# Output stage: second-half normalisation, gain and residual add reworked across the scalar, vector and GpSimd engines

A Trainium2 kernel in raw Bass, reviewed for correctness before it was run.

## The reference

~~~python
import jax, jax.numpy as jnp
from jax import lax
import numpy as np
D_MODEL = 1024
BATCH = 1
SEQ = 128
DEPTH = 2
DEC_BATCH = 1
DEC_SEQ = 1024
PAST_LEN = 128
GRID_W = 64
N_EVEN = (DEPTH + 1) // 2
N_ODD = DEPTH // 2
EPS = 1e-6
W_A = D_MODEL
H_A = 8
BW_A = W_A // H_A
CONV_W = 4
LRU_C = 8.0
W_B = D_MODEL
G_B = 8
GW_B = W_B // G_B
IN_E = 2 * W_A + 2 * W_B
OUT_E = W_A + W_B
H_C = 8
DK_C = D_MODEL // H_C
DV_C = 2 * D_MODEL // H_C
QK_C = H_C * DK_C
W_C = H_C * DV_C
IN_O = 2 * QK_C + 3 * W_C + 4 * H_C
CHUNK = 128
kernel_name = 'hybrid_rglru_fourier_mlstm_step'
def rms_norm(x, g):
    xf = x.astype(jnp.float32)
    y = xf * lax.rsqrt(jnp.mean(xf * xf, axis=-1, keepdims=True) + EPS)
    return (y * g.astype(jnp.float32)).astype(x.dtype)
def ada_mod(cond, w, b):
    m = jax.nn.silu(cond) @ w + b
    return jnp.split(m[:, None, :], 3, axis=-1)
def centred_dwconv(x, w, b):
    y = lax.conv_general_dilated(
        x, w[:, None, :].astype(x.dtype), window_strides=(1,),
        padding=[(CONV_W // 2, CONV_W - 1 - CONV_W // 2)],
        dimension_numbers=('NWC', 'WIO', 'NWC'), feature_group_count=x.shape[-1])
    return y + b
def block_diag(x, w):
    bsz, L, _ = x.shape
    nb, bi, bo = w.shape
    return jnp.einsum('blhi,hij->blhj', x.reshape(bsz, L, nb, bi), w).reshape(bsz, L, nb * bo)
def _lin_combine(e1, e2):
    a1, b1 = e1
    a2, b2 = e2
    return a1 * a2, a2 * b1 + b2
def rglru(x, w_r, b_r, w_i, b_i, lam, h0):
    r = jax.nn.sigmoid(block_diag(x, w_r) + b_r)
    i = jax.nn.sigmoid(block_diag(x, w_i) + b_i)
    log_a = -LRU_C * r * jax.nn.softplus(-lam)
    a = jnp.exp(log_a)
    u = jnp.sqrt(-jnp.expm1(2.0 * log_a)) * (i * x)
    u = u.at[:, 0].add(a[:, 0] * h0)
    _, h = lax.associative_scan(_lin_combine, (a, u), axis=1)
    return h, h[:, -1]
def mixer_ab(h, h0, w_in, conv_w, conv_b, w_r, b_r, w_i, b_i, lam, w_four, b_four, w_out):
    f32 = jnp.float32
    bsz, L, _ = h.shape
    proj = h @ w_in
    xa, za, xb, zb = jnp.split(proj, [W_A, 2 * W_A, 2 * W_A + W_B], axis=-1)
    xa = centred_dwconv(xa, conv_w, conv_b).astype(f32)
    ya = 0.0
    finals = []
    for d in range(2):
        xd = jnp.flip(xa, 1) if d else xa
        hd, hT = rglru(xd, w_r[d].astype(f32), b_r[d].astype(f32), w_i[d].astype(f32),
                       b_i[d].astype(f32), lam[d].astype(f32), h0[:, d].astype(f32))
        ya = ya + (jnp.flip(hd, 1) if d else hd)
        finals.append(hT)
    xg = xb.astype(f32).reshape(bsz, L, G_B, GW_B)
    fr = jnp.fft.fft2(xg, axes=(1, 3), norm='ortho').real
    yb = jnp.einsum('blgi,gij->blgj', fr, w_four.astype(f32)).reshape(bsz, L, W_B) + b_four.astype(f32)
    y = jnp.concatenate([ya.astype(h.dtype) * jax.nn.silu(za),
                         yb.astype(h.dtype) * jax.nn.silu(zb)], axis=-1)
    return y @ w_out, jnp.stack(finals, axis=1)
def mlstm_chunkwise(q, k, v, i_pre, f_pre, C0, n0, m0):
    bsz, L = q.shape[:2]
    nc = L // CHUNK
    def chunks(t):
        t = t.reshape((bsz, nc, CHUNK) + t.shape[2:])
        return jnp.moveaxis(t, (1, 3), (0, 2))
    mask = jnp.tril(jnp.ones((CHUNK, CHUNK), dtype=bool))
    def step(carry, xs):
        C, n, m = carry
        qc, kc, vc, ic, lfc = xs
        b = jnp.cumsum(lfc, axis=-1)
        dmat = jnp.where(mask, b[..., :, None] - b[..., None, :] + ic[..., None, :], -jnp.inf)
        m_inter = b + m[..., None]
        m_row = jnp.maximum(m_inter, jnp.max(dmat, axis=-1))
        s = jnp.einsum('bhtd,bhsd->bhts', qc, kc) * jnp.exp(dmat - m_row[..., None])
        w_inter = jnp.exp(m_inter - m_row)
        num = (jnp.einsum('bhts,bhsv->bhtv', s, vc)
               + w_inter[..., None] * jnp.einsum('bhtd,bhdv->bhtv', qc, C))
        den = jnp.sum(s, axis=-1) + w_inter * jnp.einsum('bhtd,bhd->bht', qc, n)
        hc = num / jnp.maximum(jnp.abs(den), jnp.exp(-m_row))[..., None]
        b_end = b[..., -1]
        g = b_end[..., None] - b + ic
        m_new = jnp.maximum(b_end + m, jnp.max(g, axis=-1))
        wk = jnp.exp(g - m_new[..., None])
        decay = jnp.exp(b_end + m - m_new)
        C_new = decay[..., None, None] * C + jnp.einsum('bhs,bhsd,bhsv->bhdv', wk, kc, vc)
        n_new = decay[..., None] * n + jnp.einsum('bhs,bhsd->bhd', wk, kc)
        return (C_new, n_new, m_new), hc
    xs = (chunks(q), chunks(k), chunks(v), chunks(i_pre), chunks(jax.nn.log_sigmoid(f_pre)))
    (C, n, m), h = lax.scan(step, (C0, n0, m0), xs)
    h = jnp.transpose(h, (1, 0, 3, 2, 4)).reshape(bsz, L, H_C * DV_C)
    return h, C, n, m
def mixer_c(h, C0, n0, m0, w_in, b_if, w_out):
    f32 = jnp.float32
    bsz, L, _ = h.shape
    proj = h @ w_in
    q, k, v, o, z, gp = jnp.split(
        proj, [QK_C, 2 * QK_C, 2 * QK_C + W_C, 2 * QK_C + 2 * W_C, 2 * QK_C + 3 * W_C], axis=-1)
    q = q.astype(f32).reshape(bsz, L, H_C, DK_C) * (DK_C ** -0.5)
    k = k.astype(f32).reshape(bsz, L, H_C, DK_C)
    v = v.astype(f32).reshape(bsz, L, H_C, DV_C)
    gp = gp.astype(f32).reshape(bsz, L, 2, 2, H_C) + b_if.astype(f32)
    hsum = 0.0
    Cs, ns, ms = [], [], []
    for d in range(2):
        fl = (lambda t: jnp.flip(t, 1)) if d else (lambda t: t)
        hd, Cd, nd, md = mlstm_chunkwise(fl(q), fl(k), fl(v), fl(gp[:, :, d, 0]), fl(gp[:, :, d, 1]),
                                         C0[:, d].astype(f32), n0[:, d].astype(f32), m0[:, d].astype(f32))
        hsum = hsum + fl(hd)
        Cs.append(Cd)
        ns.append(nd)
        ms.append(md)
    y = jax.nn.sigmoid(o) * hsum.astype(h.dtype) * jax.nn.silu(z)
    return y @ w_out, jnp.stack(Cs, axis=1), jnp.stack(ns, axis=1), jnp.stack(ms, axis=1)
def run_trunk(x, cond, lru0, C0, n0, m0, w_mod, b_mod, g_pre, g_post, ab, cw):
    lru_f, C_f, n_f, m_f = [], [], [], []
    for l in range(DEPTH):
        shift, scale, gate = ada_mod(cond, w_mod[l], b_mod[l])
        h = rms_norm(x, g_pre[l]) * (1.0 + scale) + shift
        if l % 2 == 0:
            e = l // 2
            y, s = mixer_ab(h, lru0[:, e], *[p[e] for p in ab])
            lru_f.append(s)
        else:
            j = l // 2
            y, Cj, nj, mj = mixer_c(h, C0[:, j], n0[:, j], m0[:, j], *[p[j] for p in cw])
            C_f.append(Cj)
            n_f.append(nj)
            m_f.append(mj)
        x = x + gate * rms_norm(y, g_post[l])
    return x, jnp.stack(lru_f, 1), jnp.stack(C_f, 1), jnp.stack(n_f, 1), jnp.stack(m_f, 1)
def setup_inputs(seed: int = 0) -> dict:
    key = jax.random.key(seed)
    ks = jax.random.split(key, 32)
    f32 = jnp.float32
    def nrm(k, shape, s):
        return jax.random.normal(k, shape, f32) * s
    u = jax.random.uniform(ks[0], (N_EVEN, 2, W_A), f32, 0.9, 0.999)
    a = u ** (1.0 / LRU_C)
    lru_lambda = jnp.log(a) - jnp.log1p(-a)
    b_if = jnp.concatenate([nrm(ks[1], (N_ODD, 2, 1, H_C), 0.1),
                            3.0 + 3.0 * jax.random.uniform(ks[2], (N_ODD, 2, 1, H_C), f32)], axis=2)
    return {
        'x_prompt': nrm(ks[3], (BATCH, SEQ, D_MODEL), 1.0),
        'x_sample': nrm(ks[4], (DEC_BATCH, DEC_SEQ, D_MODEL), 1.0),
        'c': nrm(ks[5], (DEC_BATCH, D_MODEL), 1.0),
        'state_lru': nrm(ks[6], (DEC_BATCH, N_EVEN, 2, W_A), 0.5),
        'state_mlstm_C': nrm(ks[7], (DEC_BATCH, N_ODD, 2, H_C, DK_C, DV_C), 0.05),
        'state_mlstm_n': nrm(ks[8], (DEC_BATCH, N_ODD, 2, H_C, DK_C), 0.5),
        'state_mlstm_m': jax.random.uniform(ks[9], (DEC_BATCH, N_ODD, 2, H_C), f32, 0.0, 2.0),
        'c_ctx': nrm(ks[10], (D_MODEL,), 1.0),
        'w_mod': nrm(ks[11], (DEPTH, D_MODEL, 3 * D_MODEL), 0.5 * D_MODEL ** -0.5),
        'b_mod': nrm(ks[12], (DEPTH, 3 * D_MODEL), 0.02),
        'g_pre': 1.0 + nrm(ks[13], (DEPTH, D_MODEL), 0.02),
        'g_post': 1.0 + nrm(ks[14], (DEPTH, D_MODEL), 0.02),
        'w_in_e': nrm(ks[15], (N_EVEN, D_MODEL, IN_E), D_MODEL ** -0.5),
        'conv_w': nrm(ks[16], (N_EVEN, CONV_W, W_A), CONV_W ** -0.5),
        'conv_b': nrm(ks[17], (N_EVEN, W_A), 0.02),
        'w_rg': nrm(ks[18], (N_EVEN, 2, H_A, BW_A, BW_A), BW_A ** -0.5),
        'b_rg': nrm(ks[19], (N_EVEN, 2, W_A), 0.02),
        'w_ig': nrm(ks[20], (N_EVEN, 2, H_A, BW_A, BW_A), BW_A ** -0.5),
        'b_ig': nrm(ks[21], (N_EVEN, 2, W_A), 0.02),
        'lru_lambda': lru_lambda,
        'w_four': nrm(ks[22], (N_EVEN, G_B, GW_B, GW_B), GW_B ** -0.5),
        'b_four': nrm(ks[23], (N_EVEN, W_B), 0.02),
        'w_out_e': nrm(ks[24], (N_EVEN, OUT_E, D_MODEL), OUT_E ** -0.5),
        'w_in_o': nrm(ks[25], (N_ODD, D_MODEL, IN_O), D_MODEL ** -0.5),
        'b_if': b_if,
        'w_out_o': nrm(ks[26], (N_ODD, W_C, D_MODEL), W_C ** -0.5),
    }
def reference(x_prompt, x_sample, c, state_lru, state_mlstm_C, state_mlstm_n, state_mlstm_m,
              c_ctx, w_mod, b_mod, g_pre, g_post, w_in_e, conv_w, conv_b, w_rg, b_rg, w_ig, b_ig,
              lru_lambda, w_four, b_four, w_out_e, w_in_o, b_if, w_out_o):
    f32 = jnp.float32
    ab = (w_in_e, conv_w, conv_b, w_rg, b_rg, w_ig, b_ig, lru_lambda, w_four, b_four, w_out_e)
    cw = (w_in_o, b_if, w_out_o)
    bp = x_prompt.shape[0]
    cond_ctx = jnp.broadcast_to(c_ctx[None, :], (bp, c_ctx.shape[0]))
    y_prompt, new_lru, new_C, new_n, new_m = run_trunk(
        x_prompt, cond_ctx,
        jnp.zeros((bp, N_EVEN, 2, W_A), f32),
        jnp.zeros((bp, N_ODD, 2, H_C, DK_C, DV_C), f32),
        jnp.zeros((bp, N_ODD, 2, H_C, DK_C), f32),
        jnp.zeros((bp, N_ODD, 2, H_C), f32),
        w_mod, b_mod, g_pre, g_post, ab, cw)
    y_sample, _, _, _, _ = run_trunk(
        x_sample, c, state_lru, state_mlstm_C, state_mlstm_n, state_mlstm_m,
        w_mod, b_mod, g_pre, g_post, ab, cw)
    return (y_prompt, y_sample, new_lru, new_C, new_n, new_m)
_drawn_inputs = setup_inputs
def setup_inputs(seed=0):
    import zlib
    import numpy as np
    out = dict(_drawn_inputs(seed))
    spreads = {}
    factors = {'state_mlstm_C': 8.0,
     'state_mlstm_n': 2.807,
     'state_mlstm_m': 4.761,
     'b_rg': 8.0,
     'b_ig': 6.779,
     'b_four': 6.792}
    for name, (base, spread) in spreads.items():
        noise = np.random.default_rng([zlib.crc32(name.encode()), seed]).standard_normal(out[name].shape)
        drawn = base * np.exp(spread * noise) if base else spread * noise
        out[name] = __import__('jax').numpy.asarray(drawn.astype(out[name].dtype))
    for name, factor in factors.items():
        out[name] = (out[name] * factor).astype(out[name].dtype)
    return out
~~~

## The kernel before

This version passed the check below.

Parts that the change does not touch are left out, as marked.

~~~python
import numpy as np
import concourse.bass as bass
from concourse import mybir
F32, F32R = mybir.dt.float32, mybir.dt.float32r
ALU = mybir.AluOpType
ACT = mybir.ActivationFunctionType
ds = bass.ds
P = 128
D = 1024
KC = D // P
NCTX, NLAT = 128, 1024
T = NCTX + NLAT
NT = T // P
NJ, JW = 3, T // 3
H = 8
EPS = 1e-6
GAP = 3
TP = T + GAP
JP = TP // 3
LAT = NCTX + GAP
TAP, CB, HBR, HBI, NEG, POS, H0 = 0, 4, 5, 6, 7, 8, 9
NPRM = 15
# ... lines 23 to 29 left out
def build(nc, a, out):
    sem = nc.alloc_semaphore
    bottom = [(nc.sbuf_base + 31) // 32 * 32]
    def sb(name, shape, dt=F32, at=None):
        at = bottom if at is None else at
        t = nc.alloc_sbuf_tensor_at(name, list(shape), dt, offset=at[0])
        at[0] += (int(np.prod(shape[1:])) * 4 + 31) // 32 * 32
# ... lines 37 to 39 left out
    HHI = sb("h_hi", [P, KC, T], F32R)
    h_lo_at = bottom[0]
    HLO = sb("h_lo", [P, KC, T], F32R)
    WRAW = sb("w_raw", [P, 2, KC * P])
    WHI = sb("w_hi", [P, 2, KC * P], F32R)
    WLO = sb("w_lo", [P, 2, KC * P], F32R)
    IDENT = sb("ident", [P, P])
    AM = sb("mod_scale", [P, 2, KC, 2])
    SH = sb("mod_shift", [P, 2, KC, 2])
    GP = sb("mod_gate", [P, 2, KC, 2])
    SC = sb("cond_silu", [P, 2, KC])
    VT = sb("channel_vectors", [P, 96])
    BM = VT[:, 16:64].rearrange("p (l j) -> p l j", l=2)
    GN = VT[:, 64:96].rearrange("p (g l k) -> p g l k", g=2, l=2)
    PRM = sb("lru_params", [P, KC, NPRM])
    LAM = sb("lru_lambda", [P, 2, KC])
    prm_in = sem("lru_params_loaded")
    EPSB = sb("eps", [P, 1])
    SCP = sb("cond_silu_columns", [P, KC, 32])
# ... lines 59 to 62 left out
    PS = nc.alloc_psum_tensor("psum_groups", [P, 2, 3, 512], F32)
    PX = nc.alloc_psum_tensor("psum_extra", [P, 2, 512], F32)
    gain_dram = nc.dram_tensor("gain_scratch", (2, KC, 2, P), F32).ap()
    y_dram = nc.dram_tensor("y_scratch", (16, P, T), F32).ap()
    x_dram = nc.dram_tensor("x_scratch", (T, D), F32).ap()
    SEGS = ((0, NCTX, 1), (NCTX, T, 0))
# ... lines 69 to 97 left out
    def projected(eng, pair, slot):
        eng.wait_ge(w_used, pair * 2 + slot + 1)
    def project_group(pe, pair, slot, bank, g, hi, lo, k0=0, start=True, stop=True, ready=None, middle=None):
        pe.wait_ge(w_lo, pair * 2 + slot + 1)
        for k in range(KC):
# ... lines 103 to 106 left out
            for m, (w, h) in enumerate(((WHI, hi), (WHI, lo), (WLO, hi))):
                ins = pe.matmul(bank, w[:, slot, k * P:(k + 1) * P], h(k0 + k)[:, g * JW:(g + 1) * JW],
                                start=start and k == 0 and m == 0, stop=stop and k == KC - 1 and m == 2)
        return ins
# ... lines 111 to 114 left out
    def by_bank(ap, w=JW):
        return ap.rearrange("p (j n) -> p j n", n=w)
    mod_then_residual_in = [sem(f"w_mod_then_residual_loaded_{g}") for g in range(NJ)]
    rows_in = [sem(f"x_rows_then_w_out_loaded_{k}") for k in range(KC)]
    normed, modulated, h_hi, h_lo = sem("x_normed"), sem("h_modulated"), sem("h_hi_ready"), sem("h_lo_ready")
# ... lines 120 to 127 left out
    Y_BASE = ((32, 16, 16, 16), (16, 0, 0, 0))
    yo_hi, yo_lo, y_used = sem("y_tile_hi_ready"), sem("y_tile_lo_ready"), sem("y_tile_used")
    wo_hi, wo_lo, first_lo = sem("w_out_hi_ready"), sem("w_out_lo_ready"), sem("first_operands_lo_ready")
    half_out, mean_ready, square_sum = sem("first_half_out_ready"), sem("first_half_means"), sem("second_half_square_sums")
    y_std, y_rstd, scaled = sem("y_std_ready"), sem("y_rstd_ready"), sem("out_normed")
    x_pool, x_ready, x_out = sem("x_first_half_ready"), sem("x_second_half_ready"), sem("x_stored")
    gain_turned, gain_rows, gain_in = sem("gain_turned"), sem("gain_rows_ready"), sem("gain_stored_then_spread")
    x_sum, x_std, x_rstd = sem("x_square_sums"), sem("x_std_ready"), sem("x_rstd_ready")
    x_scaled, x_turned = sem("x_scaled_by_rows"), sem("x_turned_to_channels")
    h_arg, h2_hi, h2_lo = sem("h_in_psum"), sem("h2_hi_ready"), sem("h2_lo_ready")
    DH = D // 2
    NS = 2 * NT
    EARLY = 2
# ... lines 141 to 144 left out
    WO = [[[sb(f"w_out_{l}_{b}_{c}", [P, 2, 2 * DH], F32R, at=[wo_place(l, b, c)]) for c in range(KC)]
           for b in range(2)] for l in range(2)]
    WORAW = [[[sb(f"w_out_raw_{l}_{b}_{c}", [P, 2 * DH], at=[wo_place(l, b, c) + 4 * D]) for c in range(KC)]
              for b in range(2)] for l in range(2)]
    first_at = [h_at + EARLY * 8 * D]
    YF = sb("y_first", [P, 2, 2, 4, P], F32R, at=list(first_at))
    YFRAW = sb("y_first_raw", [P, 2, 2, 4, P], at=first_at)
# ... lines 152 to 159 left out
    OUTA = sb("out_first_half", [P, NT + 1, DH], at=z)
# ... lines 161 to 163 left out
    YTHI = [sb(f"y_tile_third_hi_{c}", [P, 4, P], F32R, at=[third[c][0]]) for c in range(4)]
    YTLO = [sb(f"y_tile_third_lo_{c}", [P, 4, P], F32R, at=[third[c][1]]) for c in range(4)]
    YTRAW = [sb(f"y_tile_third_raw_{c}", [P, 4, P], at=[third[c][1]]) for c in range(4)]
    XR = sb("x_rows_residual", [P, 2, D], at=z)
    GAIN = sb("gain_rows_latent", [P, D], at=z)
    GAINC = [sb(f"gain_rows_context_{l}", [P, D], at=[(zone, h_at)[l] + 65536]) for l in range(2)]
    OUTB = sb("out_second_half", [P, DH], at=z)
    GROWS = sb("gain_rows", [4 * KC, P], at=z)
    SSA, SSB, SSX, YSTD, XSTD = (sb("rows_" + n, [P, NT], at=z) for n in ("ssa", "ssb", "ssx", "ystd", "xstd"))
    FIRST = [[(0, 0), (1, 0), (0, 1), (1, 1), (2, 0), (2, 1), (0, 2), (1, 2), (2, 2), (0, 3), (1, 3), (2, 3)],
             [(0, 0), (1, 0), (0, 1), (1, 1), (0, 2), (1, 2), (2, 0), (2, 1), (2, 2), (0, 3), (1, 3), (2, 3)]]
    def y_order(l, n, c):
        return FIRST[l].index((n, c)) if n < 3 else 4 * n + c
    def used(eng, l, n, c):
        eng.wait_ge(y_used, 4 * NS * l + y_order(l, n, c) + 1)
    def y_hi_at(l, n, c):
# ... lines 180 to 217 left out
    def wo_load(sp, l, b, c):
        src = (a["w_out_e"], a["w_out_o"])[l][0].rearrange("(k p) n -> p k n", p=P)[:, 2 * c:2 * c + 2, b * DH:(b + 1) * DH]
        sp.dma_start(WORAW[l][b][c][:].rearrange("p (k n) -> p k n", k=2), src).then_inc(rows_in[c], 16)
    def wo_split_hi(act, l, b, c):
# ... lines 222 to 236 left out
    def setup():
        XR = sb("x_rows", [P, NT, D], at=[h_at])
        XN = sb("x_normed", [P, KC, T], at=[h_lo_at])
        z = [zone]
        XT = sb("xT", [P, KC, T], at=z)
        WS = 7
        TMP = sb("norm_tmp", [P, 2, T], at=list(z))
        WM = sb("w_mod_rows", [P, WS, 2 * D], at=z)
        SQ = sb("squares", [P, 2, D], at=z)
        VR = sb("vector_rows", [P, 2, P], at=z)
        MR = sb("mod_rows", [P, 512], at=z)
        MD = sb("mod", [P, 16, 2], at=z)
        SSQ = sb("x_square_sums", [P, NT], at=z)
        STD = sb("x_inverse_std", [P, NT], at=z)
        const_in, vec_in, prm_rows_in = sem("const_loaded"), sem("vectors_loaded"), sem("lru_vectors_loaded")
        x_in = rows_in + [y_in[1][0]]
        wm_in = y_in[0] + mod_then_residual_in
        vec_turned, vec_ready = sem("vectors_turned"), sem("vectors_ready")
        x_turned, xT_dve, xT_act = (sem(s) for s in ("x_turned", "xT_by_dve", "xT_by_act"))
        cond_tanh, cond_ready, zero_ready = sem("cond_tanh"), sem("cond_ready"), sem("zeros_ready")
        x_summed, x_std, x_rstd, x_spread = (sem(s) for s in (
# ... lines 258 to 262 left out
        def on_sync(sp):
            sp.dma_start(IDENT[:], a["ident"]).then_inc(const_in, 16)
            for t in range(NT):
                src = a["x_prompt"][0] if t == 0 else a["x_sample"][0, (t - 1) * P:t * P, :]
                sp.dma_start(XR[:, t, :], src).then_inc(x_in[t], 16)
            for n in range(KC):
                if n >= WS:
# ... lines 270 to 276 left out
        def on_tensor(pe):
# ... lines 278 to 282 left out
            for t in range(NT):
# ... lines 284 to 286 left out
                for k in range(KC):
                    ins = pe.transpose(PS[:, t % 2, k // 4, (k % 4) * P:(k % 4 + 1) * P],
                                       XR[:, t, k * P:(k + 1) * P], IDENT[:])
                ins.then_inc(x_turned, 1)
            turn_vectors(1, 104, (prm_rows_in, 16 * 6))
            pe.wait_ge(x_rstd, 1)
# ... lines 293 to 310 left out
        def on_scalar(act):
            def rows(n, first, src, done):
                act.dma_start(VR[first:first + src.shape[0], n, :], src).then_inc(done, 16)
            def by_row(x):
                return x.rearrange("l (k p) -> (l k) p", p=P)
            def x_copy(t):
                act.wait_ge(x_turned, t + 1)
                act.activation(XT[:, :, t * P:(t + 1) * P],
                               PS[:, 1, 0:2, :].rearrange("p b (k n) -> p (b k) n", n=P), ACT.Copy).then_inc(xT_act, 1)
# ... lines 320 to 328 left out
            for t in range(NT):
# ... lines 330 to 337 left out
                if t >= 2:
                    act.wait_ge(x_summed, t - 1)
                act.activation(SQ[:, t % 2, :], XR[:, t, :], ACT.Square, accum_out=SSQ[:, t:t + 1]).then_inc(x_summed, 1)
                if t % 2 == 0 and t:
                    x_copy(t - 1)
# ... lines 343 to 364 left out
        def on_vector(dve):
# ... lines 366 to 372 left out
            for t in range(0, NT, 2):
                dve.wait_ge(x_turned, t + 1)
                dve.tensor_copy(XT[:, :, t * P:(t + 1) * P],
                                PS[:, 0, 0:2, :].rearrange("p b (k n) -> p (b k) n", n=P)).then_inc(xT_dve, 1)
# ... lines 377 to 421 left out
    GZ = sb("z_silu", [P, T], at=mix_zone)
    ZH = sb("z_half", [P, T], at=mix_zone)
    YT = sb("mixed_y", [P, T], at=mix_zone)
    FIN = sb("lru_final", [P, 2, KC], at=mix_zone)
    CH = sb("channel_dft", [P, 2, P], at=mix_zone)
    TB = sb("token_dft", [P, 8, 2, P], at=mix_zone)
    WF = sb("w_four", [P, 2, P], at=mix_zone)
# ... lines 429 to 431 left out
    XB = sb("xb", [P, T], at=mix_zone)
    xb_out = sem("xb_ready")
    CW = sb("channel_weights", [P, 2, P], at=mix_zone)
    ZT = sb("z_tanh_a", [P, T], at=list(mix_zone))
    split_zone = [mix_zone[0] + 4 * T]
    GWH = sb("gate_weights_hi", [P, 4, P], F32R, at=split_zone)
    GWL = sb("gate_weights_lo", [P, 4, P], F32R, at=split_zone)
    Z = sb("token_major", [P, NT, 2, P], at=mix_zone)
    assert split_zone[0] <= mix_zone[0]
    split_zone = list(mix_zone)
    XCH = sb("xa_convolved_hi", [P, TP + 2], F32R, at=split_zone)
    XCL = sb("xa_convolved_lo", [P, TP + 2], F32R, at=split_zone)
    S = sb("butterfly", [P, 2, 4, 2, P], at=mix_zone)
    M = sb("butterfly_mid", [P, 4, 2, P], at=mix_zone)
    TF = sb("transformed", [P, 8, 2, P], at=mix_zone)
    MD = sb("mod_rest", [P, 32, 2], at=mix_zone)
    MR = sb("mod_rest_rows", [P, 4, 2 * P], at=list(mix_zone))
# ... lines 449 to 451 left out
    def lru():
        z = list(lru_zone)
        XA = sb("xa_padded", [P, TP + 3], at=z)
        LT = sb("lru_softplus", [P, 3, 2 * KC], at=z)
        GW = sb("gate_weights", [P, 4, P], at=z)
        XC = sb("xa_convolved", [P, TP], at=z)
# ... lines 458 to 460 left out
        A = sb("decay", [P, 2, TP], at=z)
        HT = sb("tanh_then_state", [P, 2, TP], at=z)
# ... lines 463 to 561 left out
        def on_scalar(act):
# ... lines 563 to 585 left out
            def block_of(i, first, last=False):
# ... lines 587 to 606 left out
                def decay_squared(d):
                    act.activation(HT[:, d, :], T1[:, d, :], ACT.Tanh, scale=prm(i, POS + 5 * d),
                                   bias=prm(i, POS + 5 * d)).then_inc(r_tanh, 1)
                    act.wait_ge(r_tanh, i * 4 + 2 + 2 * d)
                    act.activation(T1[:, d, :], A[:, d, :], ACT.Square).then_inc(squared, 1)
                gate_i_out(0)
                gate_r_out(0)
# ... lines 614 to 641 left out
        def on_vector(dve):
# ... lines 643 to 712 left out
            LINKS = ch.n - before
# ... lines 714 to 719 left out
    def fourier():
        WM = sb("w_mod_rest", [P, KC, D], at=[zone])
# ... lines 722 to 730 left out
        dve_chain = sem("fourier_dve_chain")
        half = 1.0 / np.sqrt(2.0)
        def on_sync(sp):
            def w_mod_columns(q):
# ... lines 735 to 786 left out
        def on_tensor(pe):
            pe.wait_ge(table_in, 48)
            def channel_weights(m, slot):
# ... lines 790 to 795 left out
                ins.then_inc(cw_done, 1)
            def to_tokens(first, last, bank, done):
                for t in range(first, last):
                    ins = pe.matmul(bank(t - first), XB[:, t * P:(t + 1) * P], CW[:].rearrange("p a n -> p (a n)"),
                                    start=True, stop=True, skip_group_check=True)
                ins.then_inc(done, 1)
            def token_transform(i):
                pe.wait_ge(tf_ready, i + 1)
# ... lines 804 to 886 left out
        def on_vector(dve):
# ... lines 888 to 890 left out
            def eight_points(i):
# ... lines 892 to 903 left out
                ch.link(tt(TF[:, 6, 1], M[:, 2, 1], M[:, 3, 0], add))
                ch.link(dve.tensor_scalar(odd[:, 1::2], odd[:, 1::2], float(half), None, ALU.mult))
                tt(S[:, 0, 0:2, 0], odd[:, 1::2, 0], odd[:, 1::2, 1], add)
                tt(S[:, 0, 0:2, 1], odd[:, 1::2, 1], odd[:, 1::2, 0], sub)
# ... lines 908 to 968 left out
    def outputs(l, next_tiles):
        SEQ = 4 * KC
        def bank(n):
            return PS[:, 0, n % 3, :]
        def turned_at(t):
# ... lines 974 to 976 left out
        def h_cols(x, t):
            return x[:, :, t * P:(t + 1) * P]
        def out_half(t):
            return OUTA[:, t + 1, :]
        def gain(t):
            return GAINC[l] if t == 0 else GAIN
        def products(pe, n, k):
            b, c = n // NT, k // 4
            if k % 4 == 0:
                y_split(pe, l, n, c)
            y_hi, y_lo = y_hi_at(l, n, c)[:, k % 4, :], y_lo_at(l, n, c)[:, k % 4, :]
            w = [WO[l][b][k // 2][:, part, k % 2 * DH:(k % 2 + 1) * DH] for part in range(2)]
            for m, (y, part) in enumerate(((y_hi, 0), (y_lo, 0), (y_hi, 1))):
                ins = pe.matmul(bank(n), y, w[part], start=k == 0 and m == 0, stop=k == 2 * KC - 1 and m == 2)
            if k % 4 == 3:
                ins.then_inc(y_used, 1)
        def first_products(pe, k0, k1):
            if l and k0 == 0:
                pe.wait_ge(mlstm_evacuated, 8 * H)
            for k in range(k0, k1):
                if k % 2 == 0:
                    wo_split(pe, l, 0, k // 2)
                for n in range(2):
                    products(pe, n, k)
        def alone(pe, k0, k1):
            for k in range(k0, k1):
                products(pe, 2, k)
        def on_sync(sp):
            def load_residual(t):
                if t >= 2:
                    sp.wait_ge(x_out, 16 * (NT * l + t - 1))
                    if l == 0:
                        sp.wait_ge(x_turned, t - 1)
                if l:
                    src = x_dram[t * P:(t + 1) * P, :]
                else:
                    src = a["x_prompt"][0] if t == 0 else a["x_sample"][0, (t - 1) * P:t * P, :]
                sp.dma_start(XR[:, t % 2, :], src).then_inc(mod_then_residual_in[t % 2], 16)
            def store_x(t):
                sp.wait_ge(x_pool, NT * l + t + 1)
                sp.wait_ge(x_ready, NT * l + t + 1)
                if l:
                    dst = out["y_prompt"][0] if t == 0 else out["y_sample"][0, (t - 1) * P:t * P, :]
                else:
                    dst = x_dram[t * P:(t + 1) * P, :]
                sp.dma_start(dst, XR[:, t % 2, :]).then_inc(x_out, 16)
            for n in range(NS):
                t = n - NT
                for c in range(4):
                    if n == 0:
                        continue
                    if n + 2 < NS - 1:
                        used(sp, l, n, c)
                        y_load(sp, l, n + 2, c)
                    elif n + 2 == NS - 1:
                        sp.wait_ge(*((x_pool, NT + 2 * c + 1) if l else (x_turned, 2 * c + 1)))
                        y_load(sp, l, n + 2, c)
                    if c == 1 and t >= 1:
                        store_x(t - 1)
                if n < KC:
                    wo_load(sp, l, 1, n)
                if n == 4:
                    if l == 0:
                        sp.wait_ge(gain_rows, 1)
                        sp.dma_start(gain_dram.rearrange("l k c p -> (l k c) p"), GROWS[:]).then_inc(gain_in, 16)
                        sp.wait_ge(gain_in, 16)
                    for c, dst in enumerate((GAIN, GAINC[l])):
                        sp.dma_start(dst[:].rearrange("q (k p) -> q k p", p=P),
                                     gain_dram[l, :, c, :].partition_broadcast(P)).then_inc(gain_in, 16)
                if t in (-2, -1):
                    load_residual(t + 2)
                if 1 <= t < NT - 1:
                    load_residual(t + 1)
                if n == NS - 2 and next_tiles:
                    used(sp, l, n, 3)
                    w_load(sp, *at_seq(SEQ), next_tiles[0])
                    w_load(sp, *at_seq(SEQ + 1), next_tiles[1])
            store_x(NT - 1)
            if next_tiles:
                w_load(sp, *at_seq(SEQ + 2), next_tiles[2])
                w_load(sp, *at_seq(SEQ + 3), next_tiles[3])
            else:
                sp.wait_ge(x_out, 16 * NT * (l + 1))
        def on_gpsimd(pool):
            for t in range(NT):
                pool.wait_ge(mod_then_residual_in[t % 2], 16 * (2 + (NT + 1 - t % 2) // 2 * l + t // 2))
                pool.wait_ge(scaled, 2 * (NT * l + t) + 1)
                pool.tensor_tensor(XR[:, t % 2, 0:DH], out_half(t), XR[:, t % 2, 0:DH], ALU.add).then_inc(x_pool, 1)
        def on_tensor(pe):
            def turn_gain():
                pe.wait_ge(mod_rest_ready, 1)
                pe.transpose(PX[0:4 * KC, 0, 0:P], GP[:].rearrange("p l k c -> p (l k c)"), IDENT[:]).then_inc(gain_turned, 1)
            def turn(t):
                pe.wait_ge(x_scaled, t + 1)
                for k in range(KC):
                    half = out_half(t) if k < KC // 2 else OUTB[:]
                    ins = pe.transpose(h_view(t)[:, k, :], half[:, k % 4 * P:(k % 4 + 1) * P], IDENT[:])
                ins.then_inc(x_turned, 1)
            if l:
                first_products(pe, 6, 12)
                alone(pe, 0, 12)
            else:
                first_products(pe, 0, 8)
                alone(pe, 0, 8)
                first_products(pe, 8, 12)
                alone(pe, 8, 12)
            first_products(pe, 12, 16)
            alone(pe, 12, 16)
            if l == 0:
                turn_gain()
            for n in range(3, NS):
                t = n - NT
                if 3 <= n < NT + 3:
                    pe.wait_ge(half_out, NT * l + n - 2)
                elif n >= NT + 3:
                    pe.wait_ge(scaled, 2 * (NT * l + t - 2))
                for k in range(2 * KC):
                    if n == NT and k % 2 == 0:
                        wo_split(pe, l, 1, k // 2)
                    products(pe, n, k)
                    if k == 11 and l == 0 and t >= 1:
                        turn(t - 1)
            if next_tiles:
                def gates_part(g):
                    return project_group(pe, *at_seq(SEQ), PS[:, 1, g, 0:JW], g, h2hi, h2lo)
                def q_part(g):
                    return project_group(pe, *at_seq(SEQ + 1), PS[:, 0, g, 0:JW], g, h2hi, h2lo)
                pe.wait_ge(h2_lo, 3)
                pe.wait_ge(scaled, 2 * NT - 4)
                q_part(0)
                pe.wait_ge(h2_lo, NT - 1)
                gates_part(0)
                turn(NT - 1)
                pe.wait_ge(scaled, 2 * NT)
                q_part(1)
                gates_part(1)
                pe.wait_ge(h2_lo, NT)
                gates_part(2).then_inc(w_used, 1)
                q_part(2).then_inc(w_used, 1)
        def on_scalar(act):
            def first_half(t):
                used(act, l, t, 3)
                act.activation(out_half(t), bank(t), ACT.Copy)
                if t:
                    act.wait_ge(half_out, NT * l + t)
                act.activation(OUTB[:], bank(t), ACT.Square, accum_out=SSA[:, t:t + 1]).then_inc(half_out, 1)
            def second_half(t):
                used(act, l, NT + t, 3)
                act.wait_ge(*((half_out, NT * (l + 1)) if t == 0 else (x_ready, NT + t) if l else (x_turned, t)))
                act.activation(OUTB[:], bank(NT + t), ACT.Square, accum_out=SSB[:, t:t + 1]).then_inc(square_sum, 1)
                if t == 0:
                    act.wait_ge(mean_ready, l + 1)
                act.wait_ge(square_sum, NT * l + t + 1)
                act.activation(YSTD[:, t:t + 1], SSB[:, t:t + 1], ACT.Sqrt, scale=1.0 / D, bias=SSA[:, t:t + 1]).then_inc(y_std, 1)
            def square_x(t):
                act.wait_ge(x_pool, t + 1)
                act.wait_ge(x_ready, t + 1)
                if t >= 2:
                    act.wait_ge(h2_lo, t - 1)
                act.activation(turned_at(t), XR[:, t % 2, :].rearrange("p (b n) -> p b n", b=2), ACT.Square,
                               accum_out=SSX[:, t:t + 1]).then_inc(x_sum, 1)
                act.wait_ge(x_sum, t + 1)
                act.activation(XSTD[:, t:t + 1], SSX[:, t:t + 1], ACT.Sqrt, scale=1.0 / D, bias=EPSB[:]).then_inc(x_std, 1)
                act.wait_ge(x_rstd, t + 1)
                act.activation(out_half(t), XR[:, t % 2, 0:DH], ACT.Copy, scale=XSTD[:, t:t + 1])
                act.activation(OUTB[:], XR[:, t % 2, DH:D], ACT.Copy, scale=XSTD[:, t:t + 1]).then_inc(x_scaled, 1)
            def next_h(t):
                act.wait_ge(h_arg, 2 * t + 2)
                act.activation(h_cols(H2HI, t), h_view(t), ACT.Copy).then_inc(h2_hi, 1)
            for n, c in FIRST[l][2:] if l else FIRST[l]:
                if n == 0 and (l or c >= 2):
                    wo_split_hi(act, l, 0, 2 * c)
                y_split_hi(act, l, n, c)
                if n == 1 and (l or c >= 2):
                    wo_split_hi(act, l, 0, 2 * c + 1)
            for c in range(3):
                y_split_hi(act, l, 3, c)
            first_half(0)
            first_half(1)
            y_split_hi(act, l, 3, 3)
            wo_split_hi(act, l, 1, 0)
            for n in range(3, NS + 1):
                t = n - NT
                if t <= 0:
                    first_half(n - 1)
                    if n == 3 and l == 0:
                        act.wait_ge(gain_turned, 1)
                        act.activation(GROWS[:], PX[0:4 * KC, 0, 0:P], ACT.Copy).then_inc(gain_rows, 1)
                    for c in ((n - 2,) if n < 7 else (5, 6) if n == 7 else (7,) if n == 8 else ()):
                        wo_split_hi(act, l, 1, c)
                else:
                    second_half(t - 1)
                    if l == 0 and t >= 2:
                        next_h(t - 2)
                for c in range(2):
                    if n + 1 < NS:
                        y_split_hi(act, l, n + 1, c)
                if l == 0 and t >= 1:
                    square_x(t - 1)
                for c in range(2, 4):
                    if n + 1 < NS:
                        y_split_hi(act, l, n + 1, c)
                if next_tiles and n == NS - 1:
                    used(act, l, NS - 3, 3)
                    for s in range(2):
                        w_split_hi(act, *at_seq(SEQ + s))
            if l == 0:
                next_h(NT - 1)
        def on_vector(dve):
            def second_half(t):
                x = XR[:, t % 2, :]
                g = gain(t)
                if t == 0:
                    dve.wait_ge(gain_in, 16 + 32 * (l + 1))
                dve.wait_ge(y_std, NT * l + t + 1)
                dve.reciprocal(YSTD[:, t:t + 1], YSTD[:, t:t + 1]).then_inc(y_rstd, 1)
                dve.wait_ge(y_rstd, NT * l + t + 1)
                dve.scalar_tensor_tensor(out_half(t), out_half(t), YSTD[:, t:t + 1], g[:, 0:DH],
                                         ALU.mult, ALU.mult).then_inc(scaled, 1)
                dve.scalar_tensor_tensor(OUTB[:], bank(NT + t), YSTD[:, t:t + 1], g[:, DH:D],
                                         ALU.mult, ALU.mult).then_inc(scaled, 1)
                dve.wait_ge(mod_then_residual_in[t % 2], 16 * (2 + (NT + 1 - t % 2) // 2 * l + t // 2))
                dve.wait_ge(scaled, 2 * (NT * l + t) + 2)
                dve.tensor_tensor(x[:, DH:D], OUTB[:], x[:, DH:D], ALU.add).then_inc(x_ready, 1)
            def invert_x(t):
                dve.wait_ge(x_std, t + 1)
                dve.reciprocal(XSTD[:, t:t + 1], XSTD[:, t:t + 1]).then_inc(x_rstd, 1)
            def modulate_h(t):
                cond = 1 if t == 0 else 0
                dve.wait_ge(x_turned, t + 1)
                for n, (v, op) in enumerate(((AM, ALU.mult), (SH, ALU.add))):
                    if n:
                        dve.wait_ge(h_arg, 2 * t + 1)
                    dve.tensor_tensor(h_view(t), h_view(t), v[:, 1, :, cond].unsqueeze(2).to_broadcast([P, KC, P]),
                                      op).then_inc(h_arg, 1)
            def rest_of_h(t):
                dve.wait_ge(h2_hi, t + 1)
                dve.tensor_tensor(h_cols(H2LO, t), h_view(t), h_cols(H2HI, t).bitcast(F32), ALU.subtract).then_inc(h2_lo, 1)
            for n, c in FIRST[l][9 if l else 2:]:
                if n == 0 and c >= 2:
                    wo_split_lo(dve, l, 0, 2 * c)
                y_split_lo(dve, l, n, c)
                if n == 1 and c >= 2:
                    wo_split_lo(dve, l, 0, 2 * c + 1)
            for c in range(4):
                y_split_lo(dve, l, 3, c)
            wo_split_lo(dve, l, 1, 0)
            for n in range(3, NS + 1):
                t = n - NT
                if t <= 0:
                    for c in ((n - 2,) if n < 7 else (5, 6) if n == 7 else (7,) if n == 8 else ()):
                        wo_split_lo(dve, l, 1, c)
                    if t == 0:
                        dve.wait_ge(half_out, NT * (l + 1))
                        dve.tensor_scalar(SSA[:], SSA[:], 1.0 / D, EPS, ALU.mult, ALU.add).then_inc(mean_ready, 1)
                else:
                    second_half(t - 1)
                    if l == 0 and t >= 2:
                        rest_of_h(t - 2)
                for c in range(2):
                    if n + 1 < NS:
                        y_split_lo(dve, l, n + 1, c)
                if l == 0 and t >= 1:
                    invert_x(t - 1)
                for c in range(2, 4):
                    if n + 1 < NS:
                        y_split_lo(dve, l, n + 1, c)
                if next_tiles and n == NS - 1:
                    for s in range(2):
                        w_split_lo(dve, *at_seq(SEQ + s))
                if l == 0 and t >= 1:
                    modulate_h(t - 1)
            if l == 0:
                rest_of_h(NT - 1)
        return {"sync": on_sync, "gpsimd": on_gpsimd, "tensor": on_tensor, "scalar": on_scalar, "vector": on_vector,
                "first_products": first_products}
    w_o = a["w_in_o"][0]
    DK, DV = P, 2 * P
    DV1 = DV + 1
    QCOL, KCOL, VCOL, OCOL, ZCOL = 0, D, 2 * D, 4 * D, 6 * D
    SEQ0 = 33
    ROWS_N = 40
    rows_dram = nc.dram_tensor("gate_rows", (2, 2, H, T), F32).ap()
    dec_dram = nc.dram_tensor("decay_rows", (2, H, NT), F32).ap()
    def v_tile(j, half):
        return w_o.rearrange("(k p) n -> p k n", p=P)[:, 4 * half:4 * half + 4, ds(j * DV + VCOL, DV)]
    last_outputs = outputs(1, None)
    def mlstm():
        z = [h_at]
        by_parity = [(sb(f"q_t_{p}", [P, T], at=z), sb(f"k_t_{p}", [P, T], at=z)) for p in range(1)]
        V0 = sb("v_rows_0", [P, NT, DV1], at=z)
        DM0 = sb("decay_matrix_0", [P, 2, T], at=z)
        G = sb("out_gate", [P, 2 * T], at=z)
        TO = sb("o_tanh", [P, T], at=z)
        TZ = sb("z_tanh", [P, T], at=z)
        GP_ROWS = sb("gate_products", [P, T], at=list(z))
        V1 = sb("v_rows_1", [P, NT, DV1], at=z)
        by_parity.append((sb("q_t_1", [P, T], at=z), sb("k_t_1", [P, T], at=z)))
        TOK = sb("token_scalars", [P, 3, 2, H, NT], at=z)
        DEC = sb("chunk_decay", [P, 2, H, NT], at=z)
        C = sb("state", [P, 2, DV1], at=z)
        CC = sb("context_state", [P, 2, DV1], at=z)
        MK = sb("causal", [P, 2, P], at=z)
        TK = sb("head_scalars", [P, 3, 2, NT], at=z)
        DC = sb("head_decay", [P, 2, NT], at=z)
        TA = sb("next_head_a", [P, 2, NT], at=z)
        R = sb("inverse_den", [P, 2], at=z)
        BI, BF, M0 = (sb("row_" + n, [ROWS_N, 1], at=z) for n in ("b_i", "b_f", "m0"))
        MP, ME, DR, NM = (sb("chunk_" + n, [ROWS_N, NT], at=z) for n in ("m_before", "m_end", "decay", "m_new"))
# ... lines 1286 to 1289 left out
        QW = sb("q_carry", [P, 2, T], at=z)
        KW = sb("k_rows", [P, 2, T], at=z)
        HS = sb("h_rows", [P, NT, DV], at=z)
        QT, KT = ([t[n] for t in by_parity] for n in range(2))
        V = [V0, V1]
        DM = [DM0, DM1]
        IG, FG, E, S, S2, RST, M = (sb("rows_" + n, [ROWS_N, T], at=rows_z) for n in (
            "i", "f", "e", "s", "s2", "reset", "m"))
        WI, WK, B, DEL, A = IG, FG, E, S, RST
# ... lines 1299 to 1306 left out
        BANK = [PS[:, 1, 0], PS[:, 1, 1], PS[:, 1, 2], PX[:, 0], PX[:, 1]]
        NUM, KV = BANK[0:2], BANK[3:5]
        KS_BANK = [BANK[2], BANK[3], BANK[4], BANK[0], BANK[1], BANK[2]]
        ROUNDS = [(0, 4), (4, 8), (8, 9)]
# ... lines 1311 to 1462 left out
        def on_tensor(pe):
# ... lines 1464 to 1471 left out
            def k_and_scores(h, q, post, rounds):
                for r in rounds:
# ... lines 1474 to 1480 left out
                    for t in range(t0, t1):
                        dst = KS_BANK[r][:, (t - t0) * P:(t - t0 + 1) * P]
                        cols = slice(t * P, (t + 1) * P)
                        if r < 3:
                            ins = pe.transpose(dst, KT[q][:, cols], IDENT[:])
                        else:
                            ins = pe.matmul(dst, KT[q][:, cols], QT[q][:, cols], start=True, stop=True,
                                            skip_group_check=True)
                    ins.then_inc(ks_done, 1)
# ... lines 1490 to 1498 left out
            def step(h, q, s, post):
# ... lines 1500 to 1519 left out
                for d in range(2):
                    t = s if d == 0 or s == 0 else 9 - s
                    cols = slice(t * P, (t + 1) * P)
                    ins = pe.matmul(NUM[d][:, 0:DV1], DM[q][:, d, cols], V[q][:, t, :], start=True, stop=s == 0)
                    if s:
                        ins = pe.matmul(NUM[d][:, 0:DV1], QW[:, d, cols], C[:, d, :], start=False, stop=True)
                ins.then_inc(num_done, 1)
            def values(j, first, last, done, middle=None):
                for k in range(KC):
                    half, kk = divmod(k, 4)
                    if kk == 0:
                        pair_n, slot = pair(j, 2 + half)
                        pe.wait_ge(w_lo, pair_n * 2 + slot + 1)
                        if middle and half:
                            middle()
                    cols = slice(kk * DV, (kk + 1) * DV)
                    for t in range(first, last):
                        n = t - first
                        dst = PS[:, 0, n // 2, n % 2 * DV:(n % 2 + 1) * DV]
                        for m, (h, w) in enumerate(((H2HI, WHI), (H2HI, WLO), (H2LO, WHI))):
                            ins = pe.matmul(dst, h[:, k, t * P:(t + 1) * P], w[:, slot, cols],
                                            start=k == 0 and m == 0 and n % 2 == 0, stop=k == KC - 1 and m == 2,
                                            skip_group_check=True)
                    if done is None and kk == 3:
                        ins.then_inc(w_used, 1)
                if done is not None:
                    ins.then_inc(done, 1)
            def body(j, p, qkv, ml, post):
                h, q = j - 1, 1 - p
# ... lines 1549 to 1665 left out
        def on_vector(dve):
# ... lines 1667 to 1874 left out
            LINKS = 60
# ... lines 1876 to 1936 left out
INS = ["x_prompt", "x_sample", "c", "state_lru", "state_mlstm_C", "state_mlstm_n", "state_mlstm_m", "c_ctx", "w_mod",
       "b_mod", "g_pre", "g_post", "w_in_e", "conv_w", "conv_b", "w_rg", "b_rg", "w_ig", "b_ig", "lru_lambda",
       "w_four", "b_four", "w_out_e", "w_in_o", "b_if", "w_out_o"]
OUTS = [("y_prompt", (1, NCTX, D)), ("y_sample", (1, NLAT, D)), ("new_lru", (1, 1, 2, D)),
        ("new_C", (1, 1, 2, H, 128, 256)), ("new_n", (1, 1, 2, H, 128)), ("new_m", (1, 1, 2, H))]
def kernel(**inputs):
# ... lines 1943 to 1947 left out
    a = {n[3:]: nc.dram_tensor(n, x.shape, mybir.dt.from_np(x.dtype), kind="ExternalInput").ap()
         for n, x in arrays.items()}
    out = {n: nc.dram_tensor(n, shape, F32, kind="ExternalOutput").ap() for n, shape in OUTS}
# ... lines 1951 to 1954 left out
~~~

## The change

The change shortens the per-tile chain at the end of each layer's output projection. The gain multiply no longer waits for the inverse standard deviation. VectorE scales both halves by the gain as soon as the products are ready, while ScalarE writes its squares into a spare PSUM bank. One fused multiply-add per half then applies the inverse deviation and adds the residual, so the GpSimd add and its handoff disappear.

~~~diff
--- before.py
+++ after.py
@@ -1057,12 +1057,9 @@
                 w_load(sp, *at_seq(SEQ + 3), next_tiles[3])
             else:
                 sp.wait_ge(x_out, 16 * NT * (l + 1))
         def on_gpsimd(pool):
-            for t in range(NT):
-                pool.wait_ge(mod_then_residual_in[t % 2], 16 * (2 + (NT + 1 - t % 2) // 2 * l + t // 2))
-                pool.wait_ge(scaled, 2 * (NT * l + t) + 1)
-                pool.tensor_tensor(XR[:, t % 2, 0:DH], out_half(t), XR[:, t % 2, 0:DH], ALU.add).then_inc(x_pool, 1)
+            pass
         def on_tensor(pe):
             def turn_gain():
                 pe.wait_ge(mod_rest_ready, 1)
                 pe.transpose(PX[0:4 * KC, 0, 0:P], GP[:].rearrange("p l k c -> p (l k c)"), IDENT[:]).then_inc(gain_turned, 1)
@@ -1089,8 +1086,9 @@
                 if 3 <= n < NT + 3:
                     pe.wait_ge(half_out, NT * l + n - 2)
                 elif n >= NT + 3:
                     pe.wait_ge(scaled, 2 * (NT * l + t - 2))
+                    pe.wait_ge(square_sum, NT * l + t - 2)
                 for k in range(2 * KC):
                     if n == NT and k % 2 == 0:
                         wo_split(pe, l, 1, k // 2)
                     products(pe, n, k)
@@ -1102,13 +1100,15 @@
                 def q_part(g):
                     return project_group(pe, *at_seq(SEQ + 1), PS[:, 0, g, 0:JW], g, h2hi, h2lo)
                 pe.wait_ge(h2_lo, 3)
                 pe.wait_ge(scaled, 2 * NT - 4)
+                pe.wait_ge(square_sum, NT - 2)
                 q_part(0)
                 pe.wait_ge(h2_lo, NT - 1)
                 gates_part(0)
                 turn(NT - 1)
                 pe.wait_ge(scaled, 2 * NT)
+                pe.wait_ge(square_sum, NT)
                 q_part(1)
                 gates_part(1)
                 pe.wait_ge(h2_lo, NT)
                 gates_part(2).then_inc(w_used, 1)
@@ -1121,10 +1121,9 @@
                     act.wait_ge(half_out, NT * l + t)
                 act.activation(OUTB[:], bank(t), ACT.Square, accum_out=SSA[:, t:t + 1]).then_inc(half_out, 1)
             def second_half(t):
                 used(act, l, NT + t, 3)
-                act.wait_ge(*((half_out, NT * (l + 1)) if t == 0 else (x_ready, NT + t) if l else (x_turned, t)))
-                act.activation(OUTB[:], bank(NT + t), ACT.Square, accum_out=SSB[:, t:t + 1]).then_inc(square_sum, 1)
+                act.activation(PS[:, 1, 2, :], bank(NT + t), ACT.Square, accum_out=SSB[:, t:t + 1]).then_inc(square_sum, 1)
                 if t == 0:
                     act.wait_ge(mean_ready, l + 1)
                 act.wait_ge(square_sum, NT * l + t + 1)
                 act.activation(YSTD[:, t:t + 1], SSB[:, t:t + 1], ACT.Sqrt, scale=1.0 / D, bias=SSA[:, t:t + 1]).then_inc(y_std, 1)
@@ -1187,18 +1186,21 @@
                 x = XR[:, t % 2, :]
                 g = gain(t)
                 if t == 0:
                     dve.wait_ge(gain_in, 16 + 32 * (l + 1))
+                dve.wait_ge(half_out, NT * l + t + 1)
+                dve.tensor_tensor(out_half(t), out_half(t), g[:, 0:DH], ALU.mult).then_inc(scaled, 1)
+                used(dve, l, NT + t, 3)
+                dve.wait_ge(*((half_out, NT * (l + 1)) if t == 0 else (x_ready, NT + t) if l else (x_turned, t)))
+                dve.tensor_tensor(OUTB[:], bank(NT + t), g[:, DH:D], ALU.mult).then_inc(scaled, 1)
                 dve.wait_ge(y_std, NT * l + t + 1)
                 dve.reciprocal(YSTD[:, t:t + 1], YSTD[:, t:t + 1]).then_inc(y_rstd, 1)
-                dve.wait_ge(y_rstd, NT * l + t + 1)
-                dve.scalar_tensor_tensor(out_half(t), out_half(t), YSTD[:, t:t + 1], g[:, 0:DH],
-                                         ALU.mult, ALU.mult).then_inc(scaled, 1)
-                dve.scalar_tensor_tensor(OUTB[:], bank(NT + t), YSTD[:, t:t + 1], g[:, DH:D],
-                                         ALU.mult, ALU.mult).then_inc(scaled, 1)
                 dve.wait_ge(mod_then_residual_in[t % 2], 16 * (2 + (NT + 1 - t % 2) // 2 * l + t // 2))
                 dve.wait_ge(scaled, 2 * (NT * l + t) + 2)
-                dve.tensor_tensor(x[:, DH:D], OUTB[:], x[:, DH:D], ALU.add).then_inc(x_ready, 1)
+                dve.wait_ge(y_rstd, NT * l + t + 1)
+                for half, done in ((out_half(t), x_pool), (OUTB[:], x_ready)):
+                    cols = x[:, 0:DH] if done is x_pool else x[:, DH:D]
+                    dve.scalar_tensor_tensor(cols, half, YSTD[:, t:t + 1], cols, ALU.mult, ALU.add).then_inc(done, 1)
             def invert_x(t):
                 dve.wait_ge(x_std, t + 1)
                 dve.reciprocal(XSTD[:, t:t + 1], XSTD[:, t:t + 1]).then_inc(x_rstd, 1)
             def modulate_h(t):
~~~

## The check

The check is the build for the chip, then a run in the instruction-level simulator with its race detector on. The run must end, and the outputs must be finite and agree with the reference within bounds. The ways it can end:

A. it passes
B. a data race: two accesses to the same memory (SBUF, PSUM or DRAM) that nothing orders, a PSUM bank conflict among them
C. a semaphore race: a wait that different increments can meet, or an increment or clear that is not ordered with a wait and can change what the wait sees
D. deadlock or hang: instructions wait on each other for ever, whether the build finds the cycle, the simulator stops, or the run times out
E. NaN or inf turns up in an output or on the way
F. wrong values: finite, but they differ from the reference by more than the check allows
G. a read of memory that was never written or still holds another tile's data, or an access out of bounds
H. the build refuses the kernel: no space, an operand or instruction that the hardware rules do not allow, or a check of the builder such as low-precision accumulation
I. the chip stops the program with an error

## The review, before the run

**Product banks, `bank(NT + t)` = `PS[:, 0, n % 3, :]`.** PE writes them; ScalarE and VectorE read them.

- PE refill is covered. For n >= NT+3 the previous user of the bank is tile t-3. `scaled >= 2 * (NT * l + t - 2)` covers its VectorE read, and the new `square_sum >= NT * l + t - 2` covers its ScalarE read.
- In the tail, `q_part(0)` reuses the bank of n = 15 (t = 6). It needs `scaled` 14 and `square_sum` 7, and the waits are 2·9−4 = 14 and 9−2 = 7. `q_part(1)` and `q_part(2)` wait for 18 and 9.
- The two readers are no longer ordered against each other. ScalarE runs `used(act, l, NT + t, 3)` and then Square on `bank(NT + t)`. VectorE runs `used(dve, l, NT + t, 3)` and then `dve.tensor_tensor(OUTB[:], bank(NT + t), g[:, DH:D], ALU.mult)`. Both are released by the same `y_used` count, 4·(9+t)+3+1 in layer 0.
- VectorE's second wait is `half_out`, `x_turned >= t` or `x_ready`. None of these depends on `square_sum` for tile t. Before, VectorE read the bank only after `y_std`, which follows the Square.
- For layer 0, t = 1, `turn(0)` is issued at k == 11 of n = 10, before that tile's last `y_used`. Both engines can therefore start together on all 128 partitions of one bank.
- The Trainium skill's page "PSUM — Partial Sum Buffer" says two engines on one bank and quadrant collide even when both only read. A detector that tracks banks reports this pair; one that looks only for a write in the pair does not. This is the place that deserves the least trust.

**Scratch bank `PS[:, 1, 2, :]`.**

- The Square at t and the one at t+1 are separated by ScalarE's own `act.wait_ge(square_sum, NT * l + t + 1)`.
- `gates_part(2)` comes after `square_sum >= NT`.
- The definition of `turned_at` is not shown. The [P, 2, 512] shape and the wait `h2_lo >= NT - 1` before `gates_part(0)` point to `PS[:, 1, 0:2]` alternating with `PX`, which leaves bank 2 free.
- Earlier users of the bank in the Fourier and mLSTM phases precede through the y splits, the products and `y_used`.

**`OUTB`.** At t = 0 VectorE waits for all nine `half_out`, so ScalarE's scratch writes are done. For layer 0, t > 0, `x_turned >= t` covers PE's read of the earlier `OUTB`. For layer 1, `x_ready >= NT + t` covers VectorE's own read. `square_x` writes it only after `x_ready >= t + 1`. Safe.

**`out_half(t)`.** The ScalarE copy precedes the Square that increments `half_out`, and VectorE waits `half_out >= NT * l + t + 1`. The fused op waits `scaled >= 2 * (NT * l + t) + 2`, which covers both multiplies. SP's layer-1 reload waits on `x_pool`, now incremented by the op that reads the half. Safe.

**`XR`.** VectorE waits on `mod_then_residual_in[t % 2]` before either half. `store_x` and `square_x` wait on both `x_pool` and `x_ready`. Safe.

**Counts.** `x_pool` and `x_ready` still get 9 per layer, `scaled` 18 and `square_sum` 9. Each has a single incrementing engine.

**Deadlock.** VectorE waits directly on `y_used` and `x_turned`, conditions it already met indirectly through `y_std`. `turn(t - 1)` needs `second_half(t - 1)` and the following `square_x(t - 1)`. In layer 1, SP at n = 15 waits for `x_pool` NT+7. That comes from `second_half(6)`, whose residual was queued at n = 14. No cycle.

**Removed ScalarE wait.** It protected only the old write to `OUTB`. `square_x` still inherits the order through `x_ready`.

**Shapes and numerics.** Apart from the [P, 1] columns of `YSTD` and `SSB`, all operands of the changed operations are [P, 512] fp32. The PSUM multiply has one PSUM input. The fused op computes `half * rstd + x`, which is the same formula with different rounding. `YSTD` is protected by `y_rstd`.

**Empty GpSimd body.** Likely harmless to the build.

Chances: A 38%, B 54%, C 1%, D 2%, E 1%, F 1%, G 1%, H 1%, I 1%.

Forecast: B

## The result

The version failed with a data race.

~~~text
PsumBankConflict: PSUM bank conflict (core 0): DVE READ(psum_groups) and the earlier Activation READ(psum_groups) both use PSUM bank 0, partitions 0-31, and nothing orders them: the earlier instruction is Activation instruction #384 and engine DVE is only synchronized with Activation instructions through #383. Two engines may not access one 2048-byte PSUM bank within the same 32-partition quadrant at the same time, reads included and whether or not their bytes overlap (here partitions 0-127 on Activation and 0-127 on DVE): the bank is one single-ported RAM per partition and the hardware does not arbitrate. On trn2 the NEFF runs to completion and NRT reports TRAINIUM_NC_ERROR_TYPE_PSUM_COLLISION (NRT_EXEC_COMPLETED_WITH_ERR, code 1004), a colliding read can return corrupted data and a colliding Activation or DVE write is mostly dropped; measured for every pairing of a PE write, an Activation read or write and a DVE read or write in one block, clean across quadrants and across banks. Order the two with a semaphore wait, or put them on different banks. (neuron-cc's scheduler fences such pairs, in a pass concourse does not run; Tile serializes the accesses to each PSUM bank.)
Prior Instruction I-11407 : ACT Activation wait:S[y_tile_used]>=40 out=[dt.float32@psum_groups_set+2560:[[3072, 128], [1, 512]], dt.float32@rows_ssb_161_set:[[9, 128], [1, 1]]] in=[dt.float32@psum_groups_set:[[3072, 128], [1, 512]], 0, 1, 0] func=ActivationFunctionType.Square  update:S[second_half_square_sums]++1
Current Instruction I-13147 : DVE TensorTensor wait:S[first_half_out_ready]>=9 out=[dt.float32@out_second_half_158_set:[[512, 128], [1, 512]]] in=[dt.float32@psum_groups_set:[[3072, 128], [1, 512]], dt.float32@gain_rows_context_0_156_set+512:[[1024, 128], [1, 512]]] op=AluOpType.mult  update:S[out_normed]++1
~~~

## The repair

A later version passed the same check. Against the failing version:

~~~diff
--- before.py
+++ after.py
@@ -1081,39 +1081,36 @@
             alone(pe, 12, 16)
             if l == 0:
                 turn_gain()
             for n in range(3, NS):
                 t = n - NT
                 if 3 <= n < NT + 3:
                     pe.wait_ge(half_out, NT * l + n - 2)
                 elif n >= NT + 3:
                     pe.wait_ge(scaled, 2 * (NT * l + t - 2))
-                    pe.wait_ge(square_sum, NT * l + t - 2)
                 for k in range(2 * KC):
                     if n == NT and k % 2 == 0:
                         wo_split(pe, l, 1, k // 2)
                     products(pe, n, k)
                     if k == 11 and l == 0 and t >= 1:
                         turn(t - 1)
             if next_tiles:
                 def gates_part(g):
                     return project_group(pe, *at_seq(SEQ), PS[:, 1, g, 0:JW], g, h2hi, h2lo)
                 def q_part(g):
                     return project_group(pe, *at_seq(SEQ + 1), PS[:, 0, g, 0:JW], g, h2hi, h2lo)
                 pe.wait_ge(h2_lo, 3)
                 pe.wait_ge(scaled, 2 * NT - 4)
-                pe.wait_ge(square_sum, NT - 2)
                 q_part(0)
                 pe.wait_ge(h2_lo, NT - 1)
                 gates_part(0)
                 turn(NT - 1)
                 pe.wait_ge(scaled, 2 * NT)
-                pe.wait_ge(square_sum, NT)
                 q_part(1)
                 gates_part(1)
                 pe.wait_ge(h2_lo, NT)
                 gates_part(2).then_inc(w_used, 1)
                 q_part(2).then_inc(w_used, 1)
         def on_scalar(act):
             def first_half(t):
                 used(act, l, t, 3)
                 act.activation(out_half(t), bank(t), ACT.Copy)
@@ -1183,19 +1180,19 @@
                 next_h(NT - 1)
         def on_vector(dve):
             def second_half(t):
                 x = XR[:, t % 2, :]
                 g = gain(t)
                 if t == 0:
                     dve.wait_ge(gain_in, 16 + 32 * (l + 1))
                 dve.wait_ge(half_out, NT * l + t + 1)
                 dve.tensor_tensor(out_half(t), out_half(t), g[:, 0:DH], ALU.mult).then_inc(scaled, 1)
-                used(dve, l, NT + t, 3)
+                dve.wait_ge(square_sum, NT * l + t + 1)
                 dve.wait_ge(*((half_out, NT * (l + 1)) if t == 0 else (x_ready, NT + t) if l else (x_turned, t)))
                 dve.tensor_tensor(OUTB[:], bank(NT + t), g[:, DH:D], ALU.mult).then_inc(scaled, 1)
                 dve.wait_ge(y_std, NT * l + t + 1)
                 dve.reciprocal(YSTD[:, t:t + 1], YSTD[:, t:t + 1]).then_inc(y_rstd, 1)
                 dve.wait_ge(mod_then_residual_in[t % 2], 16 * (2 + (NT + 1 - t % 2) // 2 * l + t // 2))
                 dve.wait_ge(scaled, 2 * (NT * l + t) + 2)
                 dve.wait_ge(y_rstd, NT * l + t + 1)
                 for half, done in ((out_half(t), x_pool), (OUTB[:], x_ready)):
                     cols = x[:, 0:DH] if done is x_pool else x[:, DH:D]
~~~

## Which parts matter

Each of these was run through the same check:

- only the part of the repair at lines 1090 to 1090 (from `pe.wait_ge(square_sum, NT * l + t - 2)`) of the failing version: failed with a data race, as before
- only the part of the repair at lines 1104 to 1104 (from `pe.wait_ge(square_sum, NT - 2)`) of the failing version: failed with a data race, as before
- only the part of the repair at lines 1110 to 1110 (from `pe.wait_ge(square_sum, NT)`) of the failing version: failed with a data race, as before
- only the part of the repair at lines 1192 to 1192 (from `used(dve, l, NT + t, 3)`) of the failing version: passed the check

## Why

The fault is a pair of reads of one PSUM bank that the change left without an order. ScalarE runs `act.activation(PS[:, 1, 2, :], bank(NT + t), ACT.Square, accum_out=SSB[:, t:t + 1]).then_inc(square_sum, 1)`. VectorE runs `dve.tensor_tensor(OUTB[:], bank(NT + t), g[:, DH:D], ALU.mult).then_inc(scaled, 1)`. Both operands are `PS[:, 0, n % 3, :]` over 128 partitions.

The message fixes the trip.

- The Activation waits for `y_tile_used` at 40, which is 4·(9+0)+3+1: layer 0, t = 0.
- Its input at element 0 is bank 9 % 3 = 0.
- Its output at element 2560 = 1536 + 2·512 is `PS[:, 1, 2, :]`.
- The VectorE instruction waits for `first_half_out_ready` at 9, which is `NT * (l + 1)` in the t == 0 arm, and it reads `gain_rows_context_0`. This is the same tile.

Before its multiply VectorE has passed `used(dve, l, NT + t, 3)`, the same count of 40 that releases ScalarE. It has also passed `half_out >= 9`, which comes from ScalarE's earlier first-half Squares. Neither follows the Square of tile 0. The detector says this directly: VectorE is synchronised with Activation instructions through #383, and the Square is #384.

The earlier kernel read the bank on VectorE only after `y_std` and `y_rstd`, and `y_std` comes after the Square. Moving the multiply ahead of `y_std` lost that order, and the new `used` wait did not replace it.

The deciding line of the repair replaces `used(dve, l, NT + t, 3)` with `dve.wait_ge(square_sum, NT * l + t + 1)`. The Square makes that increment on completion, so ScalarE has left the bank before VectorE reads it. ScalarE itself waits on `y_used` before the Square, so the finished product is still guaranteed. Alone, this line passed the check. It is a real cure: the two accesses can no longer overlap. The multiply still runs ahead of the wait on `y_std`.

The three removed PE waits on `square_sum` have nothing to do with the fault. Each removal alone failed with a data race, as before. In the failing version these waits held PE's refill behind ScalarE's read, while `scaled` held it behind VectorE's. After the cure every even count of `scaled` implies the matching `square_sum`: 14 implies 7 and 18 implies 9. The waits are then redundant, and the full repair passes without them.

The run reports one pair, at t = 0 in layer 0. By the code, later tiles and layer 1 lack the same order: there the extra wait is `x_turned >= t`, VectorE's own `x_ready` or, at layer 1's t = 0, the first-half count `half_out`. No run shows a conflict for those trips separately.

## On a chip

Yes, whenever the two reads overlap in time, which the common release on `y_used` allows, though no chip timing is shown. The Trainium skill's page "PSUM — Partial Sum Buffer" measures a ScalarE read against a VectorE read of one bank and quadrant as raising PSUM_COLLISION (status 1004) and mostly returning wrong data, which here would spoil `SSB` or `OUTB`. The tool message gives the same status and says that a colliding read can return corrupted data.

## The review in hindsight

The review named the exact pair and chose B. The step that decided it was listing VectorE's waits ahead of the multiply and finding that "None of these depends on `square_sum` for tile t", then recalling that the order used to come through `y_std`. Its formula 4·(9+t)+3+1 gives the 40 in the message at t = 0; the review illustrated it with t = 1, but the argument is the same.

One real weakness is the 38% left on A, for a detector that "looks only for a write in the pair". The skill page it cites counts reads against reads as collisions, and the check's list names a PSUM bank conflict as a data race, so less doubt was warranted.

The places it closed held up. The version with only the VectorE wait changed passed, so with that order in place the scratch bank, `OUTB`, `XR`, the counts and the empty GpSimd body showed no second failure of this check.

## What to carry to other kernels

When an operation is moved earlier in an engine's stream, list the orders that its old wait gave for free, and check each buffer it touches against every other engine that touches it. Two readers on different engines released by the same producer count are not ordered with each other by that count, and on one PSUM bank and quadrant two unordered reads are a conflict even though neither writes. Chaining the second reader behind the first reader's own completion count orders the pair. It can also make separate waits on the first reader redundant for whoever refills the bank after waiting for the second reader, as it did here.
